# A change to a kernel

A Trainium2 kernel in raw Bass. Each change is traced through the code before it is run; then its result is given, and at the end why.

## The inputs

From the reference program:

~~~python
D_MODEL = 1024
BATCH = 1
SEQ = 128
DEPTH = 2
DEC_BATCH = 1
DEC_SEQ = 512
PAST_LEN = 128
GRID_W = 64
N_EVEN = (DEPTH + 1) // 2
N_ODD = DEPTH // 2
CHUNK = 128
Q_BLOCK = 128
EPS = 1e-6
RET_HEADS = 8
RET_DK = 64
RET_DV = 128
RET_Q = RET_HEADS * RET_DK
RET_V = RET_HEADS * RET_DV
SSM_D_INNER = 1024
SSM_HEADDIM = 64
SSM_HEADS = SSM_D_INNER // SSM_HEADDIM
SSM_GROUPS = 4
SSM_RATIO = SSM_HEADS // SSM_GROUPS
SSM_STATE = 128
SSM_XBC = SSM_D_INNER + 2 * SSM_GROUPS * SSM_STATE
HYB_IN = 2 * RET_Q + 2 * RET_V + SSM_D_INNER + SSM_XBC + SSM_HEADS
HYB_MIX = RET_V + SSM_D_INNER
ATT_HEADS = 16
ATT_KV_HEADS = 4
ATT_RATIO = ATT_HEADS // ATT_KV_HEADS
ATT_HD = 64
ATT_QKV = (ATT_HEADS + 2 * ATT_KV_HEADS) * ATT_HD
ROT_FREQS = ATT_HD // 4
ROPE_BASE = 10000.0
FFN_HIDDEN = 2816
kernel_name = 'hybrid_retention_ssd_gqa_prefix_dit_step'
~~~

The reference program's inputs, by name, type and shape:

~~~text
x_prompt: float32 [1, 128, 1024]
x_sample: float32 [1, 512, 1024]
state_ret: float32 [1, 1, 2, 8, 64, 128]
state_ssm: float32 [1, 1, 2, 16, 128, 64]
cache_attn_k: float32 [1, 1, 128, 4, 64]
cache_attn_v: float32 [1, 1, 128, 4, 64]
c: float32 [1, 1024]
c_ctx: float32 [1024]
w_mod: float32 [2, 1024, 6144]
b_mod: float32 [2, 6144]
norm_mix: float32 [2, 1024]
norm_ffn: float32 [2, 1024]
ffn_w_up: float32 [2, 1024, 5632]
ffn_conv_w: float32 [2, 3, 5632]
ffn_conv_b: float32 [2, 5632]
ffn_w_down: float32 [2, 2816, 1024]
hyb_w_in: float32 [1, 1024, 6160]
hyb_w_out: float32 [1, 2048, 1024]
ret_log_decay: float32 [1, 2, 8]
ret_gn_gain: float32 [1, 1024]
ssm_conv_w: float32 [1, 3, 2048]
ssm_conv_b: float32 [1, 2048]
ssm_a_log: float32 [1, 2, 16]
ssm_dt_bias: float32 [1, 2, 16]
ssm_d: float32 [1, 2, 16]
ssm_norm_gain: float32 [1, 1024]
attn_w_qkv: float32 [1, 1024, 1536]
attn_q_gain: float32 [1, 64]
attn_k_gain: float32 [1, 64]
attn_w_o: float32 [1, 1024, 1024]
~~~

## The kernel

This version passes the check below. Parts that the changes do not touch are left out, as marked.

~~~python
import concourse.bass as bass
from concourse import mybir
from contextlib import ExitStack
D_MODEL, SEQ, DEC, PAST = 1024, 128, 512, 128
KT = D_MODEL // 128
FFN = 2816
FT = FFN // 128
PARTS = [8, 7, 7]
FIRST = [0, 8, 15]
NCH = 5
TOK = 644
HALF = TOK // 2
# ... lines 13 to 17 left out
AH, AG, AR, AD = 16, 4, 4, 64
EPS = 1e-6
UNIT = 1024
RAW = 4
C_ID, C_TRIF, C_TRIB, C_NEGF, C_NEGB, C_IJF, C_IJB, C_ONES, C_ID2 = [128 * n for n in range(9)]
C_COMB = C_ID2 + 64
C_SIGN = C_COMB + 2
C_RPOS = C_SIGN + 1
C_EPS = C_RPOS + 4
C_ID32 = C_EPS + 1
C_ALL = C_ID32 + 32
# ... lines 29 to 59 left out
    both = np.stack([cos, sin], 0).reshape(2, 4, 128, 64)
    return np.ascontiguousarray(both.transpose(2, 0, 1, 3)).astype(np.float32)
def build(nc, a, o):
# ... lines 63 to 65 left out
    ADD, SUB, MUL, MAX, MIN = ALU.add, ALU.subtract, ALU.mult, ALU.max, ALU.min
    class Stage:
        pass
    stages, order = {}, []
    def stage(name, K, M, src, fm=True):
        s = Stage()
        s.name, s.K, s.M, s.src, s.fm = name, K, M, src, fm
        s.u0 = sum(t.M for t in order)
        s.f0 = sum(t.M for t in order if t.fm)
        stages[name] = s
# ... lines 76 to 88 left out
        for n, (first, K) in enumerate(zip(FIRST, PARTS)):
# ... lines 90 to 94 left out
    stage("wo", KT, 8, a["attn_o"])
    ffn_stages(1)
# ... lines 97 to 108 stand in the diff
        def S(name):
            if name not in sems:
                sems[name] = ctx.enter_context(nc.semaphore(name))
            return sems[name]
        def sb(name, shape, dt=F32):
            return ctx.enter_context(nc.sbuf_tensor(name, shape, dt))
        cst = sb("cst", [128, C_ALL])
        ident = cst[:, C_ID:C_ID + 128]
        tri = [cst[:, C_TRIF:C_TRIF + 128], cst[:, C_TRIB:C_TRIB + 128]]
        ones = cst[:, C_ONES:C_ONES + 128]
        eps = cst[:, C_EPS:C_EPS + 1]
        x = sb("x", [128, KT, TOK])
        raw = sb("raw", [128, RAW, UNIT])
# ... lines 122 to 124 left out
        cond_r = sb("cond_r", [128, KT, 128])
# ... lines 126 to 138 left out
        ssq, rs = sb("ssq", [128, TOK]), sb("rs", [128, 2, NCH])
        hf2 = sb("hf2", [128, 2, TOK])
# ... lines 141 to 143 left out
        sq, tn = u_sb, t_sb
# ... lines 145 to 151 left out
        A0 = nc.sbuf_base
# ... lines 153 to 166 left out
        A = Region(A0, A_BYTES)
# ... lines 168 to 170 left out
        bTM = A("bTM", [128, NCH, 512])
        daTM = A("daTM", [128, NCH, 128])
        cum_r = A("cum_r", [128, NCH, 128], F32R)
# ... lines 174 to 185 left out
        Tx = hf2[:, :, 0:640].rearrange("p b (c t) -> p b c t", c=NCH)
        inter = nc.alloc_sbuf_tensor_at("inter", [128, 2, 4, 128], F32, offset=cond_at)
        sout = nc.alloc_sbuf_tensor_at("sout", [128, 2, 2, 4, 64], F32, offset=modrow_at)
# ... lines 189 to 194 stand in the diff
        qkT = A("qkT", [128, 8, TOK])
        kTM, vTM = A("kTM", [128, NCH, 512]), A("vTM", [128, NCH, 1024])
        gT = A("gT", [128, KT, TOK])
# ... lines 198 to 214 left out
        A = Region(A0, A_BYTES)
# ... lines 216 to 237 left out
        A = Region(A0, A_BYTES)
        hid_hi, hid_lo = A("hid_hi", [128, 8, TOK], F32R), A("hid_lo", [128, 8, TOK], F32R)
        ps = ctx.enter_context(nc.psum_tensor("ps", [128, 8, 512], F32))
        def pj(f):
            return ps[:, 2 * (f % 2):2 * (f % 2) + 2, 0:HALF]
        flat = ps[:, :, :].rearrange("p b c -> p (b c)")
        TP = flat[:, 2048:2048 + 640].rearrange("p (c t) -> p c t", c=NCH)
        B6, B7 = flat[:, 3072:3584], flat[:, 3584:4096]
# ... lines 246 to 267 left out
        MA = stages["modA"].M
        def sp_unit(sp, s, r, j):
# ... lines 270 to 277 stand in the diff
            if b >= UNITS:
                return
# ... lines 280 to 286 stand in the diff
                return
            n, i = KOF[b] * 128, b
            dve.wait_ge(S("w_hi"), i + 1 - MA + 4 * j)
            dve.tensor_tensor(w_lo[:, i % 2, 0:n], raw[:, b % RAW, 0:n], w_hi[:, i % 2, 0:n].bitcast(F32),
                              SUB).then_inc(S("w_lo"), 1)
# ... lines 292 to 299 left out
        def pe_unit(pe, s, r, j, X, used=None):
            b, f = s.u0 + r, s.f0 + r
            pe.wait_ge(S("w_lo"), b + 1 - MA + 2 * j)
            if f >= 2 or not isinstance(j, int):
                pe.wait_ge(S(f"pj_read{f % 2}"), f // 2 + j)
            for k in range(s.K):
                last = pe_tile(pe, s, r, k, b, f, X)
                if used and k < s.K - 1:
                    last.then_inc(S(used), 1)
# ... lines 309 to 321 stand in the diff
                    pe_begin(pe, s, r)
                low = None
# ... lines 324 to 330 left out
                if k == s.K - 1:
                    last.then_inc(S("pe_unit"), 1)
        def evac_wait(eng, s, r, j, step=4):
            eng.wait_ge(S("pe_unit"), s.u0 + r + 1 + step * j)
        def tp_read(s, r):
# ... lines 336 to 340 left out
        def tp_free(pe, t):
            pe.wait_ge(S("tp_read"), t)
        def tp_full(eng, t):
            eng.wait_ge(S("tp_full"), t + 1)
        H, HID = (h_hi, h_lo), (hid_hi, hid_lo)
# ... lines 346 to 361 stand in the diff
            slot = q % 2
            pe.wait_ge(S("mod_rows"), q + 1)
            for c in range(4):
                at = COLS0 + 8 * q + 2 * c
                last = pe.matmul(B7[:, at:at + 2], modrow[:, slot, c * 128:(c + 1) * 128],
                                 cst[:, C_COMB:C_COMB + 2], start=True, stop=True)
            last.then_inc(S("mod_cols"), 1)
        def pe_modA(pe):
# ... lines 370 to 381 stand in the diff
            if q >= 2:
# ... lines 383 to 394 stand in the diff
            act_split(act, MA)
        ALL_MODS = modT[:, :, :, :].rearrange("p l m g -> p (l m) g")
        ALL_BIAS = bmod[:, :, :].rearrange("p l m -> p (l m)")
        QA = 8
# ... lines 399 to 404 left out
        def sp_half(sp, i):
            for k in range(2):
                h = 2 * i + k
                if h >= 2:
                    sp.wait_ge(S("mod_mac"), 2 * (h - 1))
                sp.dma_start(mrawA[:, k, :], a["w_modB"][i:i + 1, :, k * 512:(k + 1) * 512].rearrange("a p n -> (a p) n")
                             ).then_inc(S(f"ld_half{k}"), 16)
        def sp_mod(sp, m):
            if m >= 4 * QA + 2:
                sp.wait_ge(S("mod_mac"), 4 * (m - 1))
            sp.dma_start(mrawB[:, m % 2, :], a["w_modB"][m:m + 1].rearrange("a p n -> (a p) n")).then_inc(S(f"ld_mod{m % 2}"), 16)
        def dve_mod_unit(dve, i):
            q, r = i // 4, i % 4
            for k in range(2):
                if i < 4 * QA:
                    w = mrawA[:, k, :]
                    dve.wait_ge(S(f"ld_half{k}"), 16 * (i + 1))
                else:
                    w = mrawB[:, i % 2, k * 512:(k + 1) * 512]
                    dve.wait_ge(S(f"ld_mod{i % 2}"), 16 * ((i - 4 * QA) // 2 + 1))
                for g in range(2):
                    n = 4 * i + 2 * k + g
                    c, acc = csil[:, 2 * r + k, g:g + 1], macc(q)[:, g, :]
                    if r == 0 and k == 0:
                        ins = dve.tensor_scalar(acc, w, c, None, MUL)
                    else:
                        dve.wait_ge(S("mod_mac"), n - 1)
                        ins = dve.scalar_tensor_tensor(acc, w, c, acc, MUL, ADD)
                    ins.then_inc(S("mod_mac"), 1)
            if r == 3:
                flip = flipA if q < QA else flipB
                if q:
                    dve.wait_ge(S("mod_part"), q)
                for g in range(2):
                    dve.wait_ge(S("mod_mac"), 4 * i + 3 + g)
                    dve.transpose(flip[:, 512 * g:512 * g + 512], macc(q)[:, g, :]).then_inc(S("mod_flip"), 1)
                dve.wait_ge(S("mod_flip"), 2 * q + 2)
                dve.tensor_reduce(part[:, q, :, :], flip[:, :].rearrange("p (g b c) -> p g b c", g=2, c=32), AX.X, ADD
                                  ).then_inc(S("mod_part"), 1)
# ... lines 444 to 450 left out
        def dve_mod(dve, name, cols):
# ... lines 452 to 459 left out
            else:
                src = B7[:, COLS0 + 2 * t0:COLS0 + 2 * t1].rearrange("p (m g) -> p m g", g=2)
                dve.tensor_tensor(ALL_MODS[:, t0:t1, :], src,
                                  ALL_BIAS[:, t0:t1].unsqueeze(2).to_broadcast([128, t1 - t0, 2]), ADD).then_inc(S("mod"), 1)
# ... lines 464 to 473 left out
        NORMS = ["norm00", "normS", "norm01", "norm10", "norm11"]
        APPLIED = ["norm00", "normS", "retT", "norm01", "norm10", "norm11"]
# ... lines 476 to 485 stand in the diff
            if name in WIDE and k == KT - 1:
                act.wait_ge(S("sq_add"), SQ0[name] + k - 1)
                if ready_a:
                    act.wait_ge(*ready_a)
                act.activation(sq[:, 1, half(0)], src_k[:, half(0)], ACT.Square).then_inc(S("sq_a"), 1)
                if ready:
                    act.wait_ge(*ready)
                act.activation(sq[:, 1, half(1)], src_k[:, half(1)], ACT.Square).then_inc(S("sq"), 1)
# ... lines 494 to 498 left out
            act.activation(sq[:, k % 2, :], src_k, ACT.Square).then_inc(S("sq"), 1)
        def dve_add_square(dve, name, k):
            n = SQ0[name] + k
            dve.wait_ge(S("sq"), KT * NORMS.index(name) + k + 1)
            if n:
                dve.wait_ge(S("sq_add"), n)
            if k == 0:
                dve.tensor_copy(ssq[:, :], sq[:, 0, :]).then_inc(S("sq_add"), 1)
            else:
                dve.tensor_tensor(ssq[:, :], ssq[:, :], sq[:, k % 2, :], ADD).then_inc(S("sq_add"), 1)
        MS = flat[:, 2048 + 640:2048 + 640 + NCH]
        def pe_ms(pe, name, use):
            pe.wait_ge(S("sq_add"), SQ0[name] + KT)
            tp_free(pe, use)
            for c in range(NCH):
                last = pe.matmul(MS[:, c:c + 1], ssq[:, chunk(c)], ones[:, 0:1], start=True, stop=True)
            last.then_inc(S("ms"), 1)
        def pe_wide(pe, name):
# ... lines 517 to 542 stand in the diff
        def act_warm(act):
# ... lines 544 to 553 stand in the diff
        GROUPS = ((PROMPT, 0), (SAMPLE, 128))
        def dve_apply(dve, name, src, scale, shift, hook=None):
            n0, wide = KT * APPLIED.index(name), name in WIDE
            def scaled(k):
                d = k
                if k == 0 and n0:
                    dve.wait_ge(S("h_hi"), n0)
# ... lines 561 to 567 stand in the diff
                dve.wait_ge(S("h_hi"), n0 + k + 1)
                for (c0, c1), at in GROUPS:
                    hi = h_hi[:, k, c0:c1].bitcast(F32)
                    if shift is None:
                        ins = dve.tensor_tensor(h_lo[:, k, c0:c1], tn[:, k % 2, c0:c1], hi, SUB)
# ... lines 573 to 597 stand in the diff
                    hi = h_hi[:, k, c0:c1]
                    if shift is None:
                        ins = act.activation(hi, tn[:, k % 2, c0:c1], ACT.Copy)
# ... lines 601 to 607 left out
        def act_conv_in(act, s, r, j, cw):
# ... lines 609 to 611 left out
            act.activation(two(u_sb[:, r % 2, :]), pj(s.f0 + r), ACT.Copy).then_inc(S("cv_u"), 1)
            act.activation(two(t_sb[:, r % 2, :]), pj(s.f0 + r), ACT.Identity, bias=cw[:, r + 4 * j, 3:4] if isinstance(j, int) else cw[:, ds(r + 4 * j, 1), 3],
                           scale=cw[:, r + 4 * j, 1:2] if isinstance(j, int) else cw[:, ds(r + 4 * j, 1), 1]).then_inc(tp_read(s, r), 1)
# ... lines 615 to 632 left out
        def pe_T(pe, name, i, src, ready):
            pe.wait_ge(*ready)
            tp_free(pe, tp_base[name] + i)
            for c in range(NCH):
                last = pe.transpose(TP[:, c, :], src[:, chunk(c)], ident)
            last.then_inc(S("tp_full"), 1)
        def dve_T(dve, name, i, dst):
            tp_full(dve, tpf_base[name] + i)
            dve.tensor_copy(dst, TP).then_inc(S("tp_read"), 1)
        PIECES = [(0, 0, 0, 128, 0), (1, 0, 130, HALF, 130), (1, 1, 0, 320, HALF)]
        def dve_residual(dve, s, r, gate, first=False):
# ... lines 644 to 650 left out
            ins.then_inc(tp_read(s, r), 1)
        def act_out_stage(act, s, norm=None):
            for r in range(s.M):
# ... lines 654 to 656 left out
                if norm:
                    f = s.f0 + r
                    act_square(act, norm, r, x[:, r, :], (tp_read(s, r), f // 2 + 1), (S("res_a"), WIDE.index(norm) if r == s.M - 1 else 0))
# ... lines 660 to 671 stand in the diff
                if not norm or r < s.M - 1:
                    dve_split(dve, s.u0 + r + 2)
                else:
                    dve_add_square(dve, norm, r - 1)
                dve_residual(dve, s, r, gate, norm and r == s.M - 1)
                if units is not None:
                    dve_mod_unit(dve, units + r)
                dve_late(dve, s, r)
                if r in hooks:
                    hooks[r]()
                if norm and 0 < r < s.M - 1:
                    dve_add_square(dve, norm, r - 1)
# ... lines 684 to 764 left out
        def dve_dt(dve):
# ... lines 766 to 768 left out
            def step(ins):
                n[0] += 1
                ins.then_inc(S("da"), 1)
                dve.wait_ge(S("da"), n[0])
            dve.wait_ge(tp_read(s, 0), s.f0 // 2 + 1)
# ... lines 774 to 778 left out
            step(dve.scalar_tensor_tensor(sT[:, 1, :], sT[:, 1, :], -1.0, da2[:, :], ADD, SUB))
            step(dve.tensor_tensor(da1[:, :], da1[:, :], sT[:, 0, :], ADD))
            step(dve.tensor_tensor(da1[:, :], da1[:, :], sT[:, 1, :], SUB))
# ... lines 782 to 788 stand in the diff
            return ("Y0", 0) if p == 0 else ("Y", p - 1)
        def tp_at(use):
            return tp_base[use[0]] + use[1]
# ... lines 792 to 795 left out
        def pe_bT(pe, r):
            pe_T(pe, BT[r][0], BT[r][1], bcT[:, r, :], (S("silu"), 9 + r))
        def pe_G(pe, g):
# ... lines 799 to 802 left out
            last.then_inc(S("tp_full"), 1)
        def pe_cum(pe):
            pe.wait_ge(S("tp_read"), tp_base["da"] + 1)
            for c in range(NCH):
                for d in range(2):
# ... lines 808 to 838 stand in the diff
            act.activation(bcT[:, g, 0:640].rearrange("p (c t) -> p c t", c=NCH), TP, ACT.Copy).then_inc(S("tp_read"), 1)
        def act_cum(act):
            act.wait_ge(S("cum"), 1)
            act.activation(ecum[:, :, :, :], CUM, ACT.Exp)
            act.activation(etot[:, :, 0, :], TOT[:, 1:4, 0, :], ACT.Exp)
            for k in range(3):
                ins = act.activation(etot[:, k, 1, :], TOT[:, 4 - k, 1, :], ACT.Exp)
# ... lines 846 to 861 stand in the diff
                        dst = sT[:, r % 2, :]
                    else:
# ... lines 864 to 872 stand in the diff
            dve.tensor_scalar(ncum[:, :, :, :], CUM, -1.0, None, MUL)
            dve.tensor_copy(wdt[:, :, :, :], TOT).then_inc(S("cum_c"), 1)
            dve.wait_ge(S("cum_c"), 1)
            dve.tensor_tensor(wdt[:, :, :, :], wdt[:, :, :, :], CUM, SUB).then_inc(S("cum_d"), 1)
# ... lines 877 to 883 stand in the diff
                for r in range(8):
# ... lines 885 to 899 stand in the diff
        LOADS = ((0, 0), (0, 1), None, (1, 0), (1, 1))
        def load_bank(n):
            return flat[:, 512 * (n % 2):512 * (n % 2) + 512].rearrange("p (c t) -> p c t", c=4)
        def pe_decay(pe, p, i):
# ... lines 904 to 907 left out
            def pick(r, d):
                row = 32 * d + 2 * p + r
# ... lines 910 to 921 left out
        def act_decay(act, p, i):
# ... lines 923 to 926 left out
            for b in range(4):
                (r, d), c = (LOADS[i], b) if LOADS[i] else ((b // 2, b % 2), 4)
                ins = act.activation(E[2 * (p % 2) + r][:, d, c, :], load_bank(n)[:, b, :], ACT.Exp,
                                     bias=ncum[:, c, d, 2 * p + r:2 * p + r + 1])
# ... lines 931 to 952 left out
        def pe_out(pe, p, chunks):
# ... lines 954 to 966 left out
            if chunks[-1] == NCH - 1:
                last.then_inc(S("tp_full"), 1)
        def pe_ssd(pe):
# ... lines 970 to 976 stand in the diff
                if p < PAIRS:
# ... lines 978 to 992 left out
        def act_ssd(act):
            act.wait_ge(S("cum_d"), 2)
            act_G(act, 1)
            for p in range(PAIRS + 1):
                if p < PAIRS:
                    g, at = p // 2, 2 * (p % 2)
# ... lines 999 to 1018 left out
        def dve_ssd(dve):
            dve.wait_ge(S("ld_s0"), 16)
            for p in range(PAIRS):
# ... lines 1022 to 1045 left out
                for d in range(2):
                    dve.tensor_tensor(inter[:, d, :, :].rearrange("p c (h v) -> p c h v", h=2),
                                      ITP[:, :, d, :].rearrange("p c (h v) -> p c h v", h=2),
                                      ecum[:, 1:5, d, hs].unsqueeze(3).to_broadcast([128, 4, 2, 64]), MUL).then_inc(S("ssd_sc"), 1)
                dve.wait_ge(S("ssd_v"), 5 * p + 5)
                for d in range(2):
                    dve.wait_ge(S("ssd_sc"), 2 * p + d + 1)
                    if d:
                        dve.wait_ge(S("ssd_t"), 2 * p + 1)
# ... lines 1055 to 1061 stand in the diff
                xh = xs_chunks(p).rearrange("p c (h v) -> p c h v", h=2)
                def scaled(out, by):
                    pool.tensor_tensor(out.rearrange("p c (h v) -> p c h v", h=2), xh, by, MUL).then_inc(S("ssd_v"), 1)
# ... lines 1065 to 1070 left out
                for d in range(2):
                    at = 32 * d + 2 * p
# ... lines 1073 to 1154 left out
        def act_last_g(act):
# ... lines 1156 to 1158 left out
            act.activation(two(gT[:, 7, :]), pj(s.f0 + 7), ACT.Silu).then_inc(tp_read(s, 7), 1)
        def dve_ret_in(dve):
            for n, name in enumerate(("qk", "v", "g")):
                s = stages[name]
                for r in range(7 if name == "g" else 8):
# ... lines 1164 to 1167 left out
                    elif 4 <= i < 12:
                        dve_T(dve, "v", i - 4, vTM[:, :, (i - 4) * 128:(i - 3) * 128])
                    if name == "qk" and r == 2:
                        dve_rstd(dve, "normS")
# ... lines 1172 to 1178 stand in the diff
                for h in range(RH):
                    last = act.activation(m[:, h, :], cst[:, at:at + 128], ACT.Exp, scale=lrow[:, d * 8 + h:d * 8 + h + 1])
# ... lines 1181 to 1183 left out
            act.activation(rtot[:, :, :], lpair[:, :, :], ACT.Exp, scale=128.0).then_inc(S("ret_set"), 1)
# ... lines 1185 to 1191 left out
        def pe_ret(pe):
            all_read(pe, stages["wo_ssm"].f0 + 8)
            pe.wait_ge(S("tp_read"), tp_base["normS"] + 1)
            for p in range(4):
# ... lines 1196 to 1199 left out
                for e in range(2):
                    rows = slice(64 * e, 64 * e + 64)
# ... lines 1202 to 1213 left out
                for e in range(2):
                    rows = slice(64 * e, 64 * e + 64)
# ... lines 1216 to 1229 left out
        def act_ret(act):
# ... lines 1231 to 1233 left out
            with act.Fori(0, 4) as p:
                for d in range(2):
                    for e in range(2):
                        act.activation(kw[:, d, :, 64 * e:64 * e + 64], kTM[:, :, ds(p * 128 + 64 * e, 64)], ACT.Copy,
                                       scale=rdec[:, 2 + d, ds(2 * p + e + 8 * d, 1)]).then_inc(S("ret_kw"), 1)
# ... lines 1239 to 1363 left out
        def act_flip(act, n):
# ... lines 1365 to 1370 left out
            else:
                for e in range(2):
                    for half in range(2):
                        to = K2h[64 * half:64 * half + 64, 2 * n + e, :, :]
# ... lines 1375 to 1460 left out
                    dve.tensor_copy(vtok[:, :, (i - 2) * 128:(i - 1) * 128], TP).then_inc(S("tp_read"), 1)
# ... lines 1462 to 1473 left out
        PART_OF = ((0, 2), (2, 3), (3, 4), (4, 5))
# ... lines 1475 to 1483 left out
        def pe_att(pe):
            t0 = tp_base["att"]
            def scores(n):
                g, c, r = place(n)
                b0, b1 = blocks(c)
# ... lines 1489 to 1507 left out
            def values(u, part):
                g, c, _ = place(AR * u)
                b0, b1 = blocks(c)
                p0, p1 = PART_OF[part]
# ... lines 1512 to 1585 left out
        def dve_att(dve):
# ... lines 1587 to 1590 left out
            def share(u):
                dve.wait_ge(S("at_e"), AR * u + AR)
                at = AR * (u % 2)
# ... lines 1594 to 1600 left out
                dve.tensor_copy(PT[:, u % 2, 0:nb, r, :], TP[:, 0:nb, :]).then_inc(S("tp_read"), 1)
# ... lines 1602 to 1633 left out
        def pool_att(pool):
            for u in range(N_ATT // AR):
                at = AR * (u % 2)
# ... lines 1637 to 1639 left out
                pool.tensor_tensor(dg[:, u % 2, :, :], ident.unsqueeze(1).to_broadcast([128, AR, 128]),
                                   prs[:, at:at + AR].unsqueeze(2).to_broadcast([128, AR, 128]), MUL).then_inc(S("at_d"), 1)
        def gate(l, part):
            return lambda k, g: modcol(l, part, k, g)
        def gain(l, w):
            return lambda k, g: gains[:, l, w, k, g:g + 1]
        N_SMALL = 9
        block = ctx.enter_context(nc.Block())
# ... lines 1648 to 1665 stand in the diff
            for s in order[1:]:
                if s.name == "xs":
                    for r in range(8):
                        sp_unit(sp, s, r, 0)
                        if r == 1:
                            for t, src in small:
                                sp.dma_start(t, src).then_inc(S("ld_small"), 16)
                    continue
                if s.name == "bc":
                    sp.dma_start(s0[:, :, :, :], a["s_ssm"]).then_inc(S("ld_s0"), 16)
                if s.name in ("z", "qk", "v", "g", "wo_ssm", "wo_ret") or s.name[:3] in ("up0", "dn0"):
                    for r in range(s.M):
                        sp_unit(sp, s, r, 0)
                        b = s.u0 + r - stages["qk"].u0
                        if b - 3 == i and i < 4 * QA:
                            if i == 0:
                                sp.wait_ge(S("ssd_t"), SH)
                            sp_half(sp, i)
                            i += 1
                        late = s.u0 + r - 4
# ... lines 1686 to 1698 stand in the diff
                    sp.dma_start(kpast[:, :, :], a["k_past"]).then_inc(S("ld_kpast"), 16)
                    sp.wait_ge(S("hid_ready"), FT)
                    sp.dma_start(vpast[:, :], a["v_past"]).then_inc(S("ld_vpast"), 16)
# ... lines 1702 to 1756 left out
        def _(dve):
# ... lines 1758 to 1770 left out
            dve_ret_in(dve)
# ... lines 1772 to 1778 stand in the diff
            dve_out_stage(dve, stages["wo_ret"], gate(0, 2), "norm01", None, {4: lambda: dve_mod(dve, "modC", MA // 4 + 2)})
            dve_rstd(dve, "norm01")
            dve_apply(dve, "norm01", x, gain(0, 1), gate(0, 3), lambda: dve_split(dve, stages["wo_ret"].u0 + 9))
# ... lines 1782 to 1803 left out
        def _(pe):
# ... lines 1805 to 1809 left out
            pe_stage(pe, stages["wo_ssm"], H, hready("normS"), {2: lambda: pe_mod_sum(pe, 0, 2)})
            pe_ret(pe)
# ... lines 1812 to 1829 stand in the diff
                pe_stage(pe, stages[f"dn1{n}"], HID, ("hid_ready", s.p0))
# ... lines 1831 to 1843 left out
def kernel(x_prompt, x_sample, state_ret, state_ssm, cache_attn_k, cache_attn_v, c, c_ctx,
# ... lines 1845 to 1851 left out
    A = {}
# ... lines 1853 to 1865 left out
    for at in range(0, 128, 32):
# ... lines 1867 to 1879 left out
    for at in range(0, 128, 64):
# ... lines 1881 to 1899 left out
    ins, arrays = {}, {}
# ... lines 1901 to 1903 left out
        ins[name] = nc.dram_tensor(f"in_{name}", v.shape, f, kind="ExternalInput").ap()
# ... lines 1905 to 1914 left out
~~~

## The check

Each version is built for the chip and then run in the instruction-level simulator with its race detector on. The run must end, and the outputs must be finite and agree with the reference within bounds. A version can fail by a data race, a semaphore race, a deadlock, NaN or inf, wrong values, a read of memory that it has not written, or a refusal by the build. The simulator fills memory that was never written with NaN and refuses most reads of bytes that still belong to an earlier tile.

## Change 1, to the kernel above

~~~diff
--- before.py
+++ after.py
@@ -97,12 +97,12 @@
     KOF = [s.K for s in order for _ in range(s.M)]
     UNITS = len(KOF)
     tp_base, tpf_base, n, full = {}, {}, 0, 0
-    for name, uses in (("norm00", 1), ("xs", 8), ("da", 1), ("b0", 1), ("cumT", 1), ("b", 3), ("G01", 2), ("G2", 1),
+    for name, uses in (("norm00", 1), ("da", 1), ("xs", 8), ("b", 4), ("G01", 2), ("G2", 1),
                        ("Y0", 1), ("G3", 1), ("Y", 7), ("k", 4), ("v", 8), ("normS", 1), ("retT", 8), ("norm01", 1),
                        ("norm10", 1), ("qkv", 12), ("att", AG * NCH * AR), ("norm11", 1)):
         tp_base[name], tpf_base[name] = n, full
         n += uses
-        full += 0 if name in ("norm00", "norm01", "norm10", "norm11") else uses
+        full += uses
     ctx = ExitStack()
     with ctx:
         sems = {}
@@ -189,6 +189,7 @@
         W = Region(early, A0 + A_BYTES - early)
         daT, da1, da2 = W("daT", [128, TOK]), hf2[:, 0, :], hf2[:, 1, :]
         sT = W("sT", [128, 2, TOK])
+        modw = nc.alloc_sbuf_tensor_at("modw", [128, 16 - RAW, UNIT], F32, offset=A0)
         mrawA = nc.alloc_sbuf_tensor_at("mrawA", [128, 2, 512], F32, offset=cond_at)
         maccA = nc.alloc_sbuf_tensor_at("maccA", [128, 2, 512], F32, offset=modrow_at)
         A = Region(mark, A0 + A_BYTES - mark)
@@ -270,8 +271,8 @@
             b = s.u0 + r
             if b >= MA + RAW or not isinstance(j, int) or j:
                 sp.wait_ge(S("w_lo"), b - RAW + 1 - MA + 4 * j)
-            elif b >= RAW:
-                sp.wait_ge(S("pe_unit"), b - RAW + 1)
+            else:
+                sp.wait_ge(S("pe_unit"), b - MA + 1)
             sp.dma_start(raw[:, b % RAW, 0:s.K * 128],
                          s.src[ds(r + 4 * j, 1)].rearrange("a p n -> (a p) n")).then_inc(S(f"w_in{b % RAW}"), 16)
         def act_split(act, b, j=0):
@@ -280,7 +281,7 @@
             n, i = KOF[b] * 128, b
             if i >= MA + 2:
                 act.wait_ge(S("pe_unit"), b - 1 + 4 * j)
-            act.wait_ge(S(f"w_in{b % RAW}"), 16 * (b // RAW + 1) + 16 * j)
+            act.wait_ge(S(f"w_in{b % RAW}"), 16 * ((b - MA) // RAW + 2) + 16 * j)
             act.activation(w_hi[:, i % 2, 0:n], raw[:, b % RAW, 0:n], ACT.Copy).then_inc(S("w_hi"), 1)
         def dve_split(dve, b, j=0):
             if b >= UNITS:
@@ -309,13 +310,15 @@
             last.then_inc(S("pe_unit"), 1)
         SKEW = ((0, 0), (1, 0), (0, 1), (1, 1), (0, 2), (0, 3), (1, 2), (0, 4), (0, 5), (1, 3), (0, 6), (0, 7),
                 (1, 4), (1, 5), (1, 6), (1, 7))
+        LATER = ((0, 0), (0, 1), (0, 2), (0, 3), (1, 0), (1, 1), (1, 2), (0, 4), (0, 5), (1, 3), (1, 4), (0, 6), (0, 7),
+                 (1, 5), (1, 6), (1, 7))
         def pe_begin(pe, s, r):
             b, f = s.u0 + r, s.f0 + r
             pe.wait_ge(S("w_lo"), b + 1 - MA)
             if f >= 2:
                 pe.wait_ge(S(f"pj_read{f % 2}"), f // 2)
         def pe_first(pe, units, X, ready):
-            steps = SKEW if len(units) == 2 else [(0, k) for k in range(units[0][0].K)]
+            steps = (LATER if units[0][0].name == "wo_ssm" else SKEW) if len(units) == 2 else [(0, k) for k in range(units[0][0].K)]
             for n, k in steps:
                 s, r = units[n]
                 if k == 0:
@@ -346,16 +349,19 @@
         def rows_at(q):
             return flat[:, 1024 + 512 * (q % 2):1536 + 512 * (q % 2)]
         COLS0 = 320
+        def sp_modA(sp, m):
+            to, done = (raw[:, m, :], S(f"w_in{m}")) if m < RAW else (modw[:, m - RAW, :], S(f"ld_modA{m}"))
+            sp.dma_start(to, a["w_modA"][m:m + 1].rearrange("a p n -> (a p) n")).then_inc(done, 16)
         def pe_mod_unit(pe, m):
             q, r = m // 4, m % 4
-            b = stages["modA"].u0 + m
-            pe.wait_ge(S(f"w_in{b % RAW}"), 16 * (b // RAW + 1))
+            w = raw[:, m, :] if m < RAW else modw[:, m - RAW, :]
+            pe.wait_ge(S(f"w_in{m}") if m < RAW else S(f"ld_modA{m}"), 16)
             if r == 0 and q >= 2:
                 pe.wait_ge(S("mod_rows"), q - 1)
             for k in range(2):
                 kk = 2 * r + k
                 row = 32 * (kk % 4)
-                last = pe.matmul(rows_at(q)[row:row + 32, :], cond_r[:, kk, 0:32], raw[:, b % RAW, k * 512:(k + 1) * 512],
+                last = pe.matmul(rows_at(q)[row:row + 32, :], cond_r[:, kk, 0:32], w[:, k * 512:(k + 1) * 512],
                                  start=(kk < 4), stop=(kk >= 4))
             last.then_inc(S("pe_unit"), 1)
         def pe_mod_cols(pe, q):
@@ -370,12 +376,14 @@
             pe.wait_ge(S("cond"), 2)
             for m in range(MA):
                 pe_mod_unit(pe, m)
-                if m == 5:
+                if m == 6:
                     pe.wait_ge(S("ld_cst"), 16)
-                if m % 4 == 1 and m > 4:
+                if m % 4 == 2 and m > 4:
                     pe_mod_cols(pe, m // 4 - 1)
-                if m == 10:
+                if m == 11:
                     pe_wide(pe, "norm00")
+                if m == 13:
+                    pe_spread(pe, "norm00")
             pe_mod_cols(pe, MA // 4 - 1)
         def act_rows(act, q):
             act.wait_ge(S("pe_unit"), 4 * q + 4)
@@ -383,12 +391,14 @@
                 act.wait_ge(S("mod_cols"), q - 1)
             act.activation(modrow[:, q % 2, :], rows_at(q), ACT.Copy).then_inc(S("mod_rows"), 1)
         def act_modA(act):
-            act.wait_ge(S("ld_x"), 16)
             for k in range(KT):
+                act.wait_ge(S(f"ld_x{k}"), 16)
                 act_square(act, "norm00", k, x[:, k, :])
-                if k in (1, 5):
+                if k in (1, 6):
                     act_rows(act, k // 4)
-            act.wait_ge(S("ld_cst"), 16)
+                if k == 6:
+                    act.wait_ge(S("ld_cst"), 16)
+                    act_warm(act)
             act_root(act, "norm00")
             act_rows(act, 2)
             act_rows(act, 3)
@@ -476,10 +486,11 @@
         WIDE = [p for p in NORMS if p != "normS"]
         STEP0, SQ0, TN0 = {}, {}, {}
         for p in NORMS:
-            STEP0[p] = sum(2 if q in WIDE else 1 for q in NORMS[:NORMS.index(p)])
+            STEP0[p] = NORMS.index(p)
             SQ0[p] = sum(KT - 1 if q in WIDE else KT for q in NORMS[:NORMS.index(p)])
             TN0[p] = sum(KT for q in NORMS[:NORMS.index(p)])
-        rbc = hf2[:, 0, :]
+        QC = TOK // 4
+        MSQ, rq = B6[:, 0:QC], hf2[:, 0, 0:QC]
         def half(hh):
             return slice(hh * HALF, (hh + 1) * HALF)
         def act_square(act, name, k, src_k, ready=None, ready_a=None):
@@ -517,26 +528,32 @@
             i = NORMS.index(name)
             tp_free(pe, tp_base[name])
             pe.wait_ge(S("sq_add"), SQ0[name] + KT - 1)
-            for hh in range(2):
-                pe.matmul(ps[:, 4 + hh, 0:HALF], ones, ssq[:, half(hh)], start=True, stop=False)
-            for hh in range(2):
-                if hh == 0:
+            for q in range(4):
+                pe.matmul(MSQ[32 * q:32 * q + 32, :], ones[:, 0:32], ssq[:, QC * q:QC * q + QC], start=True, stop=False)
+            for q in range(4):
+                if q == 0:
                     pe.wait_ge(S("sq_a"), WIDE.index(name) + 1)
-                else:
+                elif q == 2:
                     pe.wait_ge(S("sq"), KT * (i + 1))
-                pe.matmul(ps[:, 4 + hh, 0:HALF], ones, sq[:, 1, half(hh)], start=False, stop=True).then_inc(S("ms"), 1)
+                last = pe.matmul(MSQ[32 * q:32 * q + 32, :], ones[:, 0:32], sq[:, 1, QC * q:QC * q + QC], start=False, stop=True)
+            last.then_inc(S("ms"), 1)
         def pe_spread(pe, name):
             pe.wait_ge(S("rstd"), STEP0[name] + 1)
             tp_free(pe, tp_base[name])
+            if name in WIDE:
+                for q, c0, c1 in ((0, 0, QC), (1, QC, 2 * QC), (2, 2 * QC, 3 * QC), (3, 3 * QC, 512), (3, 512, TOK)):
+                    rows = slice(32 * q, 32 * q + 32)
+                    last = pe.matmul(flat[:, 2048 + c0:2048 + c1], cst[rows, C_COMB:C_COMB + 1].to_broadcast([32, 128]),
+                                     rq[rows, c0 - QC * q:c1 - QC * q], start=True, stop=True)
+                last.then_inc(S("tp_full"), 1)
+                return
             for c in range(NCH):
                 last = pe.matmul(TP[:, c, :], rs[:, 1, c:c + 1].to_broadcast([128, 128]), ident, start=True, stop=True)
             last.then_inc(S("tp_full"), 1)
         def act_root(act, name):
             if name in WIDE:
-                for hh in range(2):
-                    act.wait_ge(S("ms"), STEP0[name] + hh + 1)
-                    act.activation(rbc[:, half(hh)], ps[:, 4 + hh, 0:HALF], ACT.Sqrt, bias=eps,
-                                   scale=1.0 / D_MODEL).then_inc(S("root"), 1)
+                act.wait_ge(S("ms"), STEP0[name] + 1)
+                act.activation(rq, MSQ, ACT.Sqrt, bias=eps, scale=1.0 / D_MODEL).then_inc(S("root"), 1)
                 return
             act.wait_ge(S("ms"), STEP0[name] + 1)
             act.activation(rs[:, 0, :], MS, ACT.Sqrt, bias=eps, scale=1.0 / D_MODEL).then_inc(S("root"), 1)
@@ -544,10 +561,8 @@
             act.activation(warm[:, :], eps, ACT.Sqrt)
         def dve_rstd(dve, name):
             if name in WIDE:
-                for hh in range(2):
-                    dve.wait_ge(S("root"), STEP0[name] + hh + 1)
-                    dve.reciprocal(rbc[:, half(hh)], rbc[:, half(hh)]).then_inc(S("rstd"), 1)
-                dve.wait_ge(S("rstd"), STEP0[name] + 2)
+                dve.wait_ge(S("root"), STEP0[name] + 1)
+                dve.reciprocal(rq, rq).then_inc(S("rstd"), 1)
                 return
             dve.wait_ge(S("root"), STEP0[name] + 1)
             dve.reciprocal(rs[:, 1, :], rs[:, 0, :]).then_inc(S("rstd"), 1)
@@ -561,7 +576,8 @@
                 if d >= 2:
                     dve.wait_ge(S("h_ready"), n0 + k - 2 + 1)
                 for (c0, c1), at in GROUPS:
-                    by = rbc[:, c0:c1] if wide else flat[:, 2048 + at:2048 + at + c1 - c0]
+                    p0 = 2048 + (c0 if wide else at)
+                    by = flat[:, p0:p0 + c1 - c0]
                     ins = dve.scalar_tensor_tensor(tn[:, d % 2, c0:c1], src[:, k, c0:c1], scale(k, int(at > 0)), by, MUL, MUL)
                 ins.then_inc(S("tn"), 1)
             def low(k):
@@ -573,25 +589,23 @@
                     else:
                         ins = dve.scalar_tensor_tensor(h_lo[:, k, c0:c1], tn[:, k % 2, c0:c1], shift(k, int(at > 0)), hi, ADD, SUB)
                 ins.then_inc(S("h_ready"), 1)
-            if not wide:
-                tp_full(dve, tpf_base[name])
+            tp_full(dve, tpf_base[name])
             for k in range(KT + 1):
                 if k < KT:
                     scaled(k)
-                if k == KT and hook and not wide:
-                    hook()
                 if k:
                     low(k - 1)
+                if k == 4 and hook and not wide:
+                    hook()
                 if k == 1 and hook and wide:
                     hook()
             dve.memset(ssq[:, 0:1], 0.0).then_inc(S("tp_read"), 1)
         def act_apply(act, name, scale=None, shift=None, hook=None, used=None):
             wide = name in WIDE
             for k in range(KT):
-                if used and k == KT - 1:
+                if used and k == 4:
                     hook()
-                    hook = None
-                elif used:
+                elif used and k < 4:
                     act.wait_ge(S(used), k + 1)
                 act.wait_ge(S("tn"), TN0[name] + k + 1)
                 for g, ((c0, c1), at) in enumerate(GROUPS):
@@ -660,12 +674,12 @@
                     if r == s.M - 2:
                         act_warm(act)
         LATE = [("wo_ret", r) for r in range(7)]
-        for n, k in enumerate((8, 8, 4)):
+        for n, k in enumerate((8, 8, 5)):
             LATE += [(f"up0{n}", r) for r in range(1, 2 * PARTS[n], 2)] + [(f"dn0{n}", r) for r in range(k)]
-        assert len(LATE) == 81 - 4 * QA
+        assert len(LATE) == 82 - 4 * QA
         def dve_late(dve, s, r):
             if (s.name, r) in LATE:
-                dve_mod_unit(dve, 4 * QA - 1 + LATE.index((s.name, r)))
+                dve_mod_unit(dve, 4 * QA - 2 + LATE.index((s.name, r)))
         def dve_out_stage(dve, s, gate, norm=None, units=None, hooks={}):
             all_read(dve, s.f0)
             for r in range(s.M):
@@ -782,7 +796,9 @@
             dve.wait_ge(S("set"), 6)
             step(dve.tensor_scalar(daT[:, :], da1[:, :], dtp[:, 2:3], None, MUL))
             assert n[0] == 7
-        BT = [("b0", 0), ("b", 0), ("b", 1), ("b", 2)]
+        BT = [("b", r) for r in range(4)]
+        CUMT = ((slice(0, 4), B7[0:64, 0:512].rearrange("p (c t) -> p c t", c=4)),
+                (slice(4, 5), B6[0:64, 320:448].rearrange("p (c t) -> p c t", c=1)))
         GU = [("G01", 0), ("G01", 1), ("G2", 0), ("G3", 0)]
         CUM, TOT = B6[:, 0:160].rearrange("p (c d h) -> p c d h", c=NCH, d=2), B6[:, 160:320].rearrange("p (c d h) -> p c d h", c=NCH, d=2)
         def yuse(p):
@@ -808,31 +824,29 @@
                     pe.matmul(CUM[:, c, d, :], tri[d], daTM[:, c, 64 + 32 * d:64 + 32 * d + SH], start=True, stop=True)
             pe.matmul(TOT, ones, daTM[:, :, 64:128].rearrange("p c (d h) -> p c d h", d=2)[:, :, :, 0:SH],
                       start=True, stop=True).then_inc(S("cum"), 1)
-            tp_free(pe, tp_base["cumT"])
             for c in range(NCH):
                 for d in range(2):
-                    last = pe.matmul(TP[32 * d:32 * d + 32, c, :], daTM[:, c, 64 + 32 * d:96 + 32 * d], tri[d],
+                    last = pe.matmul(CUMT[c // 4][1][32 * d:32 * d + 32, c % 4, :], daTM[:, c, 64 + 32 * d:96 + 32 * d], tri[d],
                                      start=True, stop=True)
-            last.then_inc(S("tp_full"), 1)
+            last.then_inc(S("cumT"), 1)
         def pe_ssd_in(pe):
             xs_, bc = stages["xs"], stages["bc"]
             pe_first(pe, ((stages["dt"], 0), (xs_, 0)), H, hready("norm00"))
             for r in range(1, 8):
                 pe_unit(pe, xs_, r, 0, H)
-                if r >= 2:
+                if r == 1:
+                    pe_T(pe, "da", 0, daT[:, :], (S("da"), 7))
+                else:
                     pe_T(pe, "xs", r - 2, sT[:, r % 2, :], (S("silu"), r - 1))
+                if r == 3:
+                    pe_cum(pe)
             for r in range(8):
                 pe_unit(pe, bc, r, 0, H)
                 if r < 2:
                     pe_T(pe, "xs", 6 + r, sT[:, r, :], (S("silu"), 7 + r))
-                elif r == 2:
-                    pe_T(pe, "da", 0, daT[:, :], (S("da"), 7))
-                    pe_bT(pe, 0)
-                elif r == 3:
-                    pe_cum(pe)
-                elif r < 7:
-                    pe_bT(pe, r - 3)
-                if r >= 6:
+                elif r < 6:
+                    pe_bT(pe, r - 2)
+                else:
                     pe_G(pe, r - 6)
         def act_G(act, g):
             tp_full(act, tpf_at(GU[g]))
@@ -846,16 +860,21 @@
             ins.then_inc(S("cum_e"), 1)
             act.wait_ge(S("cum_d"), 1)
             act.activation(wdt[:, :, :, :], wdt[:, :, :, :], ACT.Exp).then_inc(S("cum_e"), 1)
-            tp_full(act, tpf_base["cumT"])
-            act.activation(cum_r[0:64, :, :], TP[0:64, :, :], ACT.Copy).then_inc(S("cum_e"), 1)
+            act.wait_ge(S("cumT"), 1)
+            for cs, part_ in CUMT:
+                ins = act.activation(cum_r[0:64, cs, :], part_, ACT.Copy)
+            ins.then_inc(S("cum_e"), 1)
         def act_ssd_in(act):
             for name in ("xs", "bc"):
                 s = stages[name]
                 for r in range(8):
                     c = s.c0 + r
                     evac_wait(act, s, r, 0)
-                    act_split(act, s.u0 + r + 2)
+                    if name == "xs" or r < 7:
+                        act_split(act, s.u0 + r + 2)
                     act_conv_in(act, s, r, 0, sconv[:, c - r:c - r + 8, :])
+                    if name == "bc" and r == 7:
+                        act_split(act, s.u0 + r + 2)
                     if name == "xs":
                         if r >= 2:
                             act.wait_ge(S("tp_full"), tpf_base["xs"] + r - 1)
@@ -864,9 +883,9 @@
                         dst = bcT[:, r, :]
                     act.wait_ge(S("cv_done"), c + 1)
                     act.activation(dst, t_sb[:, r % 2, :], ACT.Silu).then_inc(S("silu"), 1)
-                    if name == "bc" and r == 3:
+                    if name == "xs" and r == 3:
                         act_cum(act)
-                    if name == "bc" and r == 7:
+                    if name == "bc" and r == 6:
                         act_G(act, 0)
         def dve_cum(dve):
             dve.wait_ge(S("cum_e"), 1)
@@ -877,7 +896,9 @@
             dve.wait_ge(S("cum_e"), 3)
             dve.tensor_tensor(wdt[:, :, :, :], wdt[:, :, :, :],
                               daTM[:, :, 0:64].rearrange("p c (d h) -> p c d h", d=2)[:, :, :, 0:SH], MUL).then_inc(S("cum_d"), 1)
-            dve.tensor_tensor(cum_r[64:128, :, :], TP[0:64, :, :], cum_r[0:64, :, :].bitcast(F32), SUB).then_inc(S("tp_read"), 1)
+            for cs, part_ in CUMT:
+                ins = dve.tensor_tensor(cum_r[64:128, cs, :], part_, cum_r[0:64, cs, :].bitcast(F32), SUB)
+            ins.then_inc(S("cum_lo"), 1)
         def dve_ssd_in(dve):
             for name in ("xs", "bc"):
                 s = stages[name]
@@ -885,15 +906,15 @@
                     dve_split(dve, s.u0 + r + 2)
                     dve_conv(dve, s, r, 0, sconv[:, s.c0:s.c0 + 8, :])
                     i = s.c0 + r - 2
-                    if 0 <= i < 8:
+                    if i == -1:
+                        dve_T(dve, "da", 0, daTM[:, :, :])
+                    elif 0 <= i < 8:
                         dve_T(dve, "xs", i, xs_chunks(i))
-                    elif name == "bc" and r == 3:
+                    elif 8 <= i < 12:
+                        q = i - 8
+                        dve_T(dve, BT[q][0], BT[q][1], bTM[:, :, q * 128:(q + 1) * 128])
+                    if i == 2:
                         dve_cum(dve)
-                    elif name == "bc" and 2 <= r < 7:
-                        if r == 2:
-                            dve_T(dve, "da", 0, daTM[:, :, :])
-                        q = max(r - 3, 0)
-                        dve_T(dve, BT[q][0], BT[q][1], bTM[:, :, q * 128:(q + 1) * 128])
         KVP = flat[:, 1024:2048].rearrange("p (s d v) -> p s d v", s=4, d=2)
         ITP = flat[:, 3072:4096].rearrange("p (c d v) -> p c d v", c=4, d=2)
         PAIRS = SH // 2
@@ -970,7 +991,7 @@
             all_read(pe, stages["bc"].f0 + 8)
             pe.wait_ge(S("cum_e"), 3)
             pe.wait_ge(S("cum_d"), 2)
-            pe.wait_ge(S("tp_read"), tp_base["cumT"] + 1)
+            pe.wait_ge(S("cum_lo"), 1)
             pe.wait_ge(S("set"), 4)
             pe.wait_ge(S("ld_s0"), 16)
             for p in range(PAIRS + 1):
@@ -1055,7 +1076,7 @@
                     dve.tensor_tensor(Tx[:, p % 2, 1:5, :], Tx[:, p % 2, 1:5, :], inter[:, d, :, :], ADD).then_inc(S("ssd_t"), 1)
                 weigh(1)
         def pool_ssd(pool):
-            pool.wait_ge(S("tp_read"), tp_base["cumT"] + 1)
+            pool.wait_ge(S("tp_read"), tp_base["xs"] + 8)
             pool.wait_ge(S("cum_d"), 2)
             pool.wait_ge(S("set"), 6)
             for p in range(PAIRS):
@@ -1172,7 +1193,8 @@
                     if n + r == 0:
                         dve.wait_ge(S("st_ssm0"), 32)
                         dve.wait_ge(S("st_ssm1"), 32)
-                    dve_mod_unit(dve, 8 * n + r)
+                    if 8 * n + r < 22:
+                        dve_mod_unit(dve, 8 * n + r)
         def act_ret_setup(act):
             act.wait_ge(S("pe_unit"), stages["wo_ssm"].u0 + 8)
             for d, (m, at) in enumerate(((mTf, C_IJF), (mTb, C_IJB))):
@@ -1648,18 +1670,18 @@
         @block.sync
         def _(sp):
             sp.dma_start(cond[:, :, :], a["cond"]).then_inc(S("ld_cond"), 16)
-            modA = stages["modA"]
             small = [(ssmgain[:, :], a["ssm_gain"]), (gngain[:, :], a["gn_gain"]), (fconv[:, :, :, :], a["ffn_conv"]), (sconv[:, :, :], a["ssm_conv"]),
                      (dtp[:, 0:2], a["dt_params"]), (lpair[:, :, :], a["decay_pair"]),
                      (lrow[:, :], a["decay"].partition_broadcast(128)), (drow[:, :, :], a["ssm_d"].partition_broadcast(128)),
                      (qkgain[:, :, :], a["qk_gain"].partition_broadcast(128))]
             assert len(small) == N_SMALL
             for u in range(MA):
-                sp_unit(sp, modA, u, 0)
-                if u == 3:
-                    sp.dma_start(x[:, :, :], a["x"]).then_inc(S("ld_x"), 16)
+                sp_modA(sp, u)
+                if 1 <= u < 1 + KT:
+                    sp.dma_start(x[:, u - 1, :], a["x"][:, u - 1, :]).then_inc(S(f"ld_x{u - 1}"), 16)
+                if u == 4:
                     sp.dma_start(cst[:, :], a["consts"]).then_inc(S("ld_cst"), 16)
-                if u == 6:
+                if u == 10:
                     sp.dma_start(bmod[:, :, :], a["b_mod"]).then_inc(S("ld_bias"), 16)
                     sp.dma_start(norms[:, :, :, :], a["norms"]).then_inc(S("ld_bias"), 16)
             m, i = 4 * QA, 0
@@ -1686,13 +1708,14 @@
                         if late == stages["wo_ret"].u0:
                             sp.wait_ge(S("ret_y"), RH)
                             sp.wait_ge(S("ret_kv"), 4)
-                        for t, rt in LATE[1:]:
+                        for t, rt in LATE[2:]:
                             if stages[t].u0 + rt == late:
                                 sp_mod(sp, m)
                                 m += 1
                     continue
                 if s.name == "kv":
-                    assert m == 80
+                    sp_mod(sp, m)
+                    assert m == 79
                     sp.wait_ge(S("mod_part"), 20)
                     sp.wait_ge(S("h_ready"), KT * (APPLIED.index("retT") + 1))
                     sp.dma_start(rope[:, :, :, :], a["rope"]).then_inc(S("ld_rope"), 16)
@@ -1772,7 +1795,7 @@
             dve.wait_ge(S("mod_part"), 5)
             dve_apply(dve, "normS", xsy, lambda k, g: ssmgain[:, k:k + 1], None, lambda: dve_split(dve, stages["g"].u0 + 9))
             dve_mod(dve, "modB", MA // 4 + 1)
-            dve_out_stage(dve, stages["wo_ssm"], gate(0, 2), None, 23)
+            dve_out_stage(dve, stages["wo_ssm"], gate(0, 2), None, 22)
             dve_ret_setup(dve)
             dve_ret(dve)
             dve_ret_out(dve)
@@ -1812,18 +1835,21 @@
             pe_ret_out(pe)
             pe_stage(pe, stages["wo_ret"], H, hready("retT"), {4: lambda: pe_mod_sum(pe, 2, 8)})
             pe_wide(pe, "norm01")
+            pe_spread(pe, "norm01")
             for n in range(3):
                 s = stages[f"up0{n}"]
                 pe_stage(pe, s, H, hready("norm01") if n == 0 else None)
                 pe_stage(pe, stages[f"dn0{n}"], HID, ("hid_ready", s.p0),
                          {6: lambda: pe_mod_sum(pe, 8, 20)} if n == 2 else None)
             pe_wide(pe, "norm10")
+            pe_spread(pe, "norm10")
             pe_qkv(pe)
             pe_att(pe)
             pe.wait_ge(S("at_empty"), 1)
             pe.wait_ge(S("at_lo"), NCH * AG)
             pe_stage(pe, stages["wo"], H)
             pe_wide(pe, "norm11")
+            pe_spread(pe, "norm11")
             for n in range(3):
                 s = stages[f"up1{n}"]
                 pe_stage(pe, s, H, hready("norm11") if n == 0 else None)
~~~

### Trace

1. The diff in order, as inventory.
 - `tp_base`: "da" moves ahead of "xs", "b0" merges into "b", "cumT" goes, and wide norms now count in `tpf_base`.
 - `modw`: 12 x 4096 bytes at A0. modA units use `w_in` (m<4) or `ld_modA{m}`.
 - `sp_unit` and `act_split`: new counts. `LATER`: new skew for wo_ssm.
 - `act_modA` and `pe_modA`: new placement of rows, cols, wide and spread. x is loaded in 8 pieces.
 - Wide norms: sums in `MSQ` (bank 6), root in `rq`, spread into banks 4 and 5.
 - `dve_apply` and `act_apply`: hook at k == 4. `LATE`: 50 entries.
 - `CUMT` in B7 and B6, semaphores `cumT` and `cum_lo`.
 - `pe_ssd_in`, `act_ssd_in`, `dve_ssd_in`: da and cum are moved into the xs stage.
 - `pe_ssd` and `pool_ssd` waits; mod unit numbering 22; SP order; `pe_spread` calls.

2. Weight slots. With 16 modA units, each `w_in` gets one 16 from `sp_modA`. Unit b = 16 waits for `16 * (0 + 2)` = 32, its second load; b = 20 waits for 48. `sp_unit` at b = 16 waits for `pe_unit` >= 1, the reader of raw slot 0. At b = 19 it waits for 4, the reader of slot 3. These counts close.

3. `modw` bytes. Each tile is written by its DMA, and PE waits for 16 on that unit's own semaphore. The printed writers into the aliased region (`xs_chunks(i)`, `bcT`, `bTM`) run after projection units that PE issues behind all modA units, and matmuls complete in program order. No overlap shows in the printed lines.

4. Do the modA queues block each other? ACT at k = 1 needs `pe_unit` 4. At k = 6 it needs 8. PE at m = 6 needs `mod_rows` 1, at m = 10 it needs 2, at m = 11 all squares, and at m = 13 `rstd` 1. ACT reaches `act_root` before `act_rows(2)`. DVE's order of `dve_rstd` and `dve_mod` is left out. The printed queues advance.

5. Wide norms. QC = 161. Four `MSQ` groups lie in four different quadrants of bank 6, so each `start=True` clears only its own quadrant, as the Trainium skill's PSUM page states. `ms`, `root` and `rstd` rise by one per norm, matching `STEP0[p] = NORMS.index(p)`. The spread is cut at column 512, the bank border. Its matmuls read rows 32q and share bank 4, so they are different row tiles on one bank. The PSUM page warns of that, and it remains a possible hazard.

6. `LATE`. 7 + 22 + 21 = 50 = 82 - 32. DVE units are 0..21, then 22..29, then 30..79. On SP, `LATE[2:]` has 48 entries; the last (dn02, 4) would need late = dn02.u0 + 4, while late ends at +3. That gives m = 32 + 47 = 79, and the kv branch issues it. `sp_half(31)` waits for `mod_mac` 122, half of unit 30, which DVE reaches at wo_ret r = 0. It closes.

7. The hook at k == 4. `act_apply` waits on `used` for k = 0..3, then the hook. `LATER` uses (0,0)..(0,3) before opening unit 1, so PE does not demand `h` tile 4 before the second split. The body of the ACT hook is left out.

8. Transpose order in the xs stage. PE: da at r = 1, xs 0 at r = 2, then xs 1 and `pe_cum` at r = 3. DVE: `i = s.c0 + r - 2`. The pairing of `pe_T(... "xs", r - 2 ... (S("silu"), r - 1))` with ACT's `cv_done` of `c + 1` gives c0 = 0 for xs, and bc with `9 + r` gives 8. So i = -1 at xs r = 1, and i = 0 at r = 2. TP uses agree.

9. `CUMT` bank sharing. `cum` is raised by the TOT matmul, and PE afterwards writes B6[0:64, 320:448] for c = 4. ACT in `act_cum` waits only for `cum` 1 and reads CUM and TOT in B6, the same bank and quadrants. Does a wait order them? At r = 3 ACT waits for `tp_full` of xs 1, issued before `pe_cum`. Nothing printed orders the two, so a bank conflict is possible, depending on timing or on how strictly the checker treats banks.

10. Where do ACT and DVE perform the cum work? ACT: `if name == "xs" and r == 3: act_cum(act)`, at the end of iteration 3. Inside, after `cum_e` 1, stands `act.wait_ge(S("cum_d"), 1)`. The first `cum_d` increment is in `dve_cum`. DVE: `if i == 2: dve_cum(dve)`, which is xs r = 4. Before the change both stood at bc r == 3.

11. What must DVE pass to reach it? Iteration r = 4 begins with `dve_split(dve, s.u0 + r + 2)`, unit xs.u0 + 6. It does `dve.wait_ge(S("w_hi"), i + 1 - MA + 4 * j)`, so it needs xs.u0 + 7 - 16. `w_hi` rises once per unit in `act_split`. ACT splits xs.u0 + 2 at r = 0, + 3 at r = 1, + 4 at r = 2 and + 5 at r = 3. Unit + 6 is split only at ACT's r = 4.

12. Can ACT get there? It is an in-order queue and stands in `act_cum` at the end of r = 3, waiting for `cum_d` 1. Could an earlier split supply the missing count? Each unit is split once in order, and the xs loop already takes +2 at its first trip, so no surplus exists. DVE waits for ACT's r = 4, ACT waits for DVE's r = 4. PE does not help: it raises neither `w_hi` nor `cum_d`. The cycle holds on every schedule.

13. The remaining places: b transposes at bc r = 2..5 match DVE i = 8..11, G(0) at r = 6 matches `act_G(act, 0)`, and `pool_ssd` waits for xs 7. These agree.

14. Weighing. The bank 6 overlap of step 9 and the row tiles of step 5 are possible and depend on the checker. The cycle of steps 10 to 12 is certain and comes in the first SSD input stage. The race in B6 could be reported just before it, but the expected first failure is a stop with ACT on `cum_d` and DVE on `w_hi`.

Verdict before the run: it deadlocks (chance of passing: 3 in 100).

### Result

The version failed with a data race.

~~~text
PsumBankConflict: PSUM bank conflict (core 0): PE WRITE(ps) and the earlier PE WRITE(ps) both use PSUM bank 4, partitions 0-31, and nothing orders them: the earlier instruction is PE instruction #45 and engine PE is only synchronized with PE instructions through #40. PSUM collision: two Tensor Engine matmuls from different row tiles (stationary operands at SBUF partitions 0 and 32, tiling mode 32x128) write the same PSUM bank quadrant (partitions 0-127 and 0-127) without ordering. The PE array runs different row tiles of one tiling mode concurrently; on trn2 this is NRT error 1004 (PSUM_COLLISION) at 4 or more fp32 columns per matmul and silently wrong sums at 1-2 columns.
Prior Instruction I-8187 :  PE Matmult wait:S[tp_read]>=0 out=[dt.float32@ps_set+2048:[[4096, 128], [1, 161]]] in=[dt.float32@hf2_set:[[1288, 32], [1, 161]], dt.float32@cst_set+1088:[[1128, 32], [0, 128]]] start_tensor_calc=True stop_tensor_calc=True tile_size=(32, 128) tile_position=(0, 0) 
Current Instruction I-8188 :  PE Matmult out=[dt.float32@ps_set+2209:[[4096, 128], [1, 161]]] in=[dt.float32@hf2_set+41216:[[1288, 32], [1, 161]], dt.float32@cst_set+37184:[[1128, 32], [0, 128]]] start_tensor_calc=True stop_tensor_calc=True tile_size=(32, 128) tile_position=(32, 0) 
~~~

## Trying a fix

Step 5: I-8187 and I-8188 are the spread's q = 0 and q = 1, row tiles 0 and 32, columns 2048 and 2209 of bank 4. Full-height stationaries from `ident` remove the row tiles. Step 9's bank 6 overlap and steps 10-12's cycle are mended too.

~~~diff
--- before.py
+++ after.py
@@ -543,7 +543,7 @@
             if name in WIDE:
                 for q, c0, c1 in ((0, 0, QC), (1, QC, 2 * QC), (2, 2 * QC, 3 * QC), (3, 3 * QC, 512), (3, 512, TOK)):
-                    rows = slice(32 * q, 32 * q + 32)
-                    last = pe.matmul(flat[:, 2048 + c0:2048 + c1], cst[rows, C_COMB:C_COMB + 1].to_broadcast([32, 128]),
-                                     rq[rows, c0 - QC * q:c1 - QC * q], start=True, stop=True)
+                    pick = cst[:, C_ID + 32 * q:C_ID + 32 * q + 1].to_broadcast([128, 128])
+                    last = pe.matmul(flat[:, 2048 + c0:2048 + c1], pick,
+                                     rq[:, c0 - QC * q:c1 - QC * q], start=True, stop=True)
                 last.then_inc(S("tp_full"), 1)
                 return
@@ -853,5 +853,5 @@
             act.activation(bcT[:, g, 0:640].rearrange("p (c t) -> p c t", c=NCH), TP, ACT.Copy).then_inc(S("tp_read"), 1)
         def act_cum(act):
-            act.wait_ge(S("cum"), 1)
+            act.wait_ge(S("cumT"), 1)
             act.activation(ecum[:, :, :, :], CUM, ACT.Exp)
             act.activation(etot[:, :, 0, :], TOT[:, 1:4, 0, :], ACT.Exp)
@@ -914,5 +914,5 @@
                         q = i - 8
                         dve_T(dve, BT[q][0], BT[q][1], bTM[:, :, q * 128:(q + 1) * 128])
-                    if i == 2:
+                    if i == 1:
                         dve_cum(dve)
         KVP = flat[:, 1024:2048].rearrange("p (s d v) -> p s d v", s=4, d=2)
~~~

Column 32q of `ident` selects row 32q of `rq`, whose 128 rows are all written and finite, so every spread matmul is one full row tile. Waiting for `cumT` puts ACT's bank 6 reads behind PE's last write there. With `i == 1`, `dve_cum` and `act_cum` both stand at xs r = 3, and DVE's split needs only ACT's r = 3. Left-out users of bank 6 and of the hooks remain the risk. Chance of passing: 62 in 100.

The patched version passed the check.

The patched version passed the check; it was not run on a chip. The run confirms the full-height spread, and with it that column 32q of `ident` picks a row of the right quadrant. The 32 rows of a quadrant of `rq` hold equal values, so the run cannot tell them apart. It tests neither the `cumT` wait nor `i == 1` alone, so the run proves neither necessary. The patch cures the reported fault and gives up the spread's 32-row tiles and the overlap of ACT's `CUM` and `TOT` reads with PE's `CUMT` matmuls.

## Why change 1 failed

The Trainium skill's PSUM page gives the rule: two TensorE writes from different row tiles of one tiling mode collide in one bank and quadrant. Queue order does not separate them. Before the change, wide norms had no spread, and `pe_wide` contracted all 128 partitions through `ones`, so there was one row tile. A chip would meet the fault too: at these widths the page gives error 1004.

The trace in hindsight. Step 5 found the place: "they are different row tiles on one bank". It left this as "a possible hazard", and step 14 said that it depended on the checker. The printed loop has no wait between q = 0 and q = 1, and the page measures the error at 4 or more columns, so the conflict needed no special schedule.

Step 14 also missed the order of events. `if m == 13: pe_spread(pe, "norm00")` runs inside `pe_modA`, well before the xs stage in which the deadlock was placed.

The cycle of steps 10 to 12 follows from the printed counts, but no run reported it. The patched version lacks it, since `dve_cum` now runs at `i == 1`. The B6 overlap of step 9, also not reported by a run, is gone too, since `act_cum` waits for `cumT`. It did not depend on the checker either, as step 14 had it: a TensorE write and a ScalarE read in one bank and quadrant collide on the chip when they overlap in time.

Step 6 gave only the first wait of `sp_half(31)`. Its second is 124, which is the end of unit 30, so the conclusion stands.

To carry over. When a change gives matmuls operands at different 32-partition starts, so that they run in different row tiles, check whether their outputs share a PSUM bank and quadrant with no wait between them. Rank such a collision by where it is first issued, ahead of faults in later stages.
